# A change to a kernel

A Trainium2 kernel in Tile. Each change is traced through the code before it is run; then its result is given, and at the end why.

## The inputs

From the reference program:

~~~python
D_MODEL = 1024
BATCH = 1
SEQ = 512
DEPTH = 4
N_MIXERS = 3
RMS_EPS = 1e-6
LN_EPS = 1e-5
CONV_WIDTH = 3
SGU_CHUNK = 128
SGU_HALF = 2 * D_MODEL
SGU_GROUPS = 8
SGU_GROUP_DIM = SGU_HALF // SGU_GROUPS
RET_HEADS = 4
RET_QK_DIM = D_MODEL // RET_HEADS
RET_V_DIM = 2 * D_MODEL // RET_HEADS
RET_CHUNK = 128
ROPE_BASE = 10000.0
D_FF = -(-8 * D_MODEL // (3 * 256)) * 256
N_CONV = (DEPTH + 2) // 3
N_SGU = (DEPTH + 1) // 3
N_RET = DEPTH // 3
kernel_name = "hybrid_conv_sgu_retention_trunk"
_drawn_inputs = setup_inputs
def setup_inputs(seed: int = 0) -> dict:
    key = jax.random.key(seed)
    ks = jax.random.split(key, 20)
    f32 = jnp.float32
    nrm = lambda k, shape, scale: jax.random.normal(k, shape, f32) * scale
    D = D_MODEL
    return {
        "x": nrm(ks[0], (BATCH, SEQ, D), 1.0),
        "norm_mix_g": 1.0 + nrm(ks[1], (DEPTH, D), 0.01),
        "norm_ffn_g": 1.0 + nrm(ks[2], (DEPTH, D), 0.01),
        "final_norm_g": 1.0 + nrm(ks[3], (D,), 0.01),
        "conv_w_in": nrm(ks[4], (N_CONV, D, 3 * D), D ** -0.5),
        "conv_w": nrm(ks[5], (N_CONV, CONV_WIDTH, D), CONV_WIDTH ** -0.5),
        "conv_w_out": nrm(ks[6], (N_CONV, D, D), D ** -0.5),
        "sgu_w_in": nrm(ks[7], (N_SGU, D, 2 * SGU_HALF), D ** -0.5),
        "sgu_ln_g": 1.0 + nrm(ks[8], (N_SGU, SGU_HALF), 0.01),
        "sgu_ln_b": nrm(ks[9], (N_SGU, SGU_HALF), 0.01),
        "sgu_w_s": nrm(ks[10], (N_SGU, SGU_GROUPS, SGU_CHUNK, SGU_CHUNK), SGU_CHUNK ** -0.5),
        "sgu_b_s": 1.0 + nrm(ks[11], (N_SGU, SGU_GROUPS, SGU_CHUNK), 0.1),
        "sgu_w_out": nrm(ks[12], (N_SGU, SGU_HALF, D), SGU_HALF ** -0.5),
        "ret_w_in": nrm(ks[13], (N_RET, D, 6 * D), D ** -0.5),
        "ret_w_out": nrm(ks[14], (N_RET, 2 * D, D), (2 * D) ** -0.5),
        "ffn_w_gate": nrm(ks[15], (DEPTH, D, D_FF), D ** -0.5),
        "ffn_w_up": nrm(ks[16], (DEPTH, D, D_FF), D ** -0.5),
        "ffn_w_down": nrm(ks[17], (DEPTH, D_FF, D), D_FF ** -0.5),
    }
def setup_inputs(seed=0):
    import zlib
    import numpy as np
    out = dict(_drawn_inputs(seed))
    spreads = {}
    factors = {'norm_ffn_g': 4.336,
     'final_norm_g': 36.062,
     'sgu_ln_g': 64.0,
     'sgu_ln_b': 64.0,
     'sgu_b_s': 7.499}
    for name, (base, spread) in spreads.items():
        noise = np.random.default_rng([zlib.crc32(name.encode()), seed]).standard_normal(out[name].shape)
        drawn = base * np.exp(spread * noise) if base else spread * noise
        out[name] = __import__('jax').numpy.asarray(drawn.astype(out[name].dtype))
    for name, factor in factors.items():
        out[name] = (out[name] * factor).astype(out[name].dtype)
    return out
~~~

## The kernel

This version passes the check below.

~~~python
import math
from contextlib import ExitStack, contextmanager
from functools import partial
import numpy as np
import concourse.bacc as bacc
import concourse.bass as bass
import concourse.tile as tile
from concourse import mybir
from concourse.bass_utils import run_bass_kernel_spmd
F32 = mybir.dt.float32
F32R = mybir.dt.float32r
AF = mybir.ActivationFunctionType
ALU = mybir.AluOpType
PSUM = bass.MemoryType.PSUM
P = 128
D = 1024
T = 512
DEPTH = 4
NB = D // P
NT = T // P
FF = 2816
NF = FF // P
H = T // 2
FF_PARTS = ((0, 2), (2, 5), (5, 8), (8, 11))
SGU = 2048
GROUPS = 8
HEADS = 4
QK = 256
VD = 512
RMS_EPS = 1e-6
LN_EPS = 1e-5
AHEAD = 2
class Kernel:
    def __init__(self, ctx, tc, a):
        self.tc, self.nc, self.a = tc, tc.nc, a
        pool = lambda name, bufs, **kw: ctx.enter_context(tc.tile_pool(name=name, bufs=bufs, **kw))
        self.const = pool("const", 1)
        self.xp = pool("xp", 1)
        self.opp = pool("opp", 16)
        self.raw = pool("raw", 4)
        self.wp = pool("wp", 4)
        self.tmp = pool("tmp", 3)
        self.mcp = pool("mcp", 4)
        self.small = pool("small", 1)
        self.mm = pool("mm", 6, space=PSUM)
        self.aux = pool("aux", 2, space=PSUM)
        self.chunks, self.ready, self.next = [], {}, 0
        self.late = None
    @contextmanager
    def dense(self):
        with (
            self.tc.tile_pool(name="w7", bufs=4, reuse_waits="tile") as self.w7,
            self.tc.tile_pool(name="sums", bufs=2, reuse_waits="tile") as self.sums,
            self.tc.tile_pool(name="hid", bufs=6, reuse_waits="tile") as self.hid,
            self.tc.tile_pool(name="rp", bufs=1, reuse_waits="tile") as self.rp,
        ):
            yield
    @contextmanager
    def mixed(self):
        with self.tc.tile_pool(name="blk", bufs=30, reuse_waits="tile") as self.blk:
            yield
    def block(self, name, dt=F32):
        return self.blk.tile([P, T], dt, tag="blk", name=name)
    def pair(self, name, dt=F32R):
        return self.opp.tile([P, 2 * T], dt, tag="op", name=name)
    def temp(self, name, width=2 * T):
        return self.tmp.tile([P, width], F32, tag="tmp", name=name)
    def acc(self, name):
        return self.mm.tile([P, T], F32, tag="mm", name=name)
    def plan(self, src, nk, width):
        self.chunks.append((src, nk, width))
    def plan7(self, src):
        self.chunks.append((src, 0, 0))
    def prepare(self, i):
        nc = self.nc
        src, nk, width = self.chunks[i]
        if nk == 0:
            return self.prepare7(i)
        n = nk * width
        raw = self.raw.tile([P, n], F32, tag="raw", name=f"raw{i}")
        nc.sync.dma_start(raw, src)
        h = self.wp.tile([P, n], F32R, tag="h", name=f"wh{i}")
        nc.scalar.copy(h, raw)
        l = self.wp.tile([P, n], F32R, tag="l", name=f"wl{i}")
        nc.vector.tensor_sub(l, raw, h.bitcast(F32))
        return (h.rearrange("p (k m) -> p k m", k=nk), l.rearrange("p (k m) -> p k m", k=nk))
    def prepare7(self, i):
        nc = self.nc
        src = self.chunks[i][0]
        out = [[] for _ in range(8)]
        for half in range(2):
            raw = self.raw.tile([P, NB // 4, 4, P], F32, tag="raw", name=f"raw{i}{half}")
            nc.sync.dma_start(raw, src[half])
            sums = self.sums.tile([P, NB // 4, 4, P], F32, tag="sums", name=f"sums{i}{half}")
            a11, a12, a22, a21 = (raw[:, :, j] for j in range(4))
            s1, s2, s3, s4 = (sums[:, :, j] for j in range(4))
            nc.gpsimd.tensor_add(s1, a21, a22)
            nc.gpsimd.tensor_sub(s2, s1, a11)
            nc.gpsimd.tensor_sub(s4, a12, s2)
            nc.vector.tensor_sub(s3, a11, a21)
            for x, n, first, pool in ((raw, 3, 0, self.w7), (sums, 4, 3, self.wp)):
                h, l = (pool.tile([P, NB // 4, n, P], F32R, tag=part, name=f"w{part}{i}{half}{n}") for part in "hl")
                self.split(x[:, :, :n], h, l)
                for j in range(n):
                    out[first + j] += [(h[:, k, j], l[:, k, j]) for k in range(NB // 4)]
        return out
    def weights(self):
        i = self.next
        for j in range(i, min(i + AHEAD, len(self.chunks))):
            if j not in self.ready and (self.chunks[j][1] or self.chunks[i][1] == 0 or j == i):
                self.ready[j] = self.prepare(j)
        self.next += 1
        return self.ready.pop(i)
    def split(self, src, h, l):
        self.nc.scalar.copy(h, src)
        self.nc.vector.tensor_sub(l, src, h.bitcast(F32))
    def split_block(self, src, name):
        h, l = self.block(name + "h", F32R), self.block(name + "l", F32R)
        self.split(src, h, l)
        return h, l
    def product(self, ps, terms, first=True, last=True, more=False):
        nc = self.nc
        seq = []
        for lh, ll, rh, rl in terms[:-1]:
            seq += [(lh, rh), (lh, rl)]
        seq += [(ll, rh) for lh, ll, rh, rl in terms[:-1]]
        lh, ll, rh, rl = terms[-1]
        seq += [(lh, rh), (lh, rl), (ll, rh)]
        for i, (x, y) in enumerate(seq):
            nc.tensor.matmul(
                ps, x, y, start=first and i == 0, stop=last and i == len(seq) - 1, skip_group_check=more
            )
    def columns(self, name, acts):
        ps = self.acc(name)
        nk = 0
        while nk < len(acts):
            h, l = self.weights()
            n = h.shape[1]
            self.product(
                ps,
                [(h[:, k], l[:, k], acts[nk + k][0], acts[nk + k][1]) for k in range(n)],
                nk == 0,
                nk + n == len(acts),
            )
            nk += n
        return ps
    def columns7(self, name, then):
        nc = self.nc
        w = self.weights()
        c1, c5, c2 = (self.acc(name + n)[:, :H] for n in "152")
        m1, u2, u3, m5 = (self.mcp.tile([P, H], F32, tag="mc", name=name + "m") for i in range(4))
        xs, xt = self.xs, self.xt
        def part(ps, slot, op, at, first):
            at = slice(at * H, (at + 1) * H)
            self.product(
                ps,
                [(*w[slot][k], o[0][:, at], o[1][:, at]) for k, o in enumerate(op)],
                first,
                more=not first,
            )
        y = self.temp(name + "y")
        part(c1, 0, xs, 1, True)
        nc.scalar.copy(m1, c1)
        part(c5, 3, xt, 0, True)
        nc.scalar.copy(m5, c5)
        self.finish()
        part(c1, 4, xt, 1, False)
        nc.scalar.copy(u2, c1)
        part(c2, 1, xs, 3, True)
        nc.vector.tensor_add(y[:, H : 2 * H], c2, m1)
        part(c5, 6, xs, 2, False)
        nc.vector.tensor_add(y[:, :H], c5, u2)
        part(c1, 5, xt, 2, False)
        nc.scalar.copy(u3, c1)
        nc.vector.tensor_add(y[:, 2 * H : 3 * H], m5, u3)
        def end():
            part(c1, 2, xt, 3, False)
            then(y, c1)
        self.late = end
    def finish(self):
        end, self.late = self.late, None
        if end:
            end()
    def rows(self, name, acts):
        out = [self.acc(f"{name}{c}") for c in range(NT)]
        nk = 0
        while nk < len(acts):
            h, l = self.weights()
            n = h.shape[1]
            for c in range(NT):
                t = slice(c * P, (c + 1) * P)
                self.product(
                    out[c],
                    [(acts[nk + k][0][:, t], acts[nk + k][1][:, t], h[:, k], l[:, k]) for k in range(n)],
                    nk == 0,
                    nk + n == len(acts),
                )
            nk += n
        return out
    def squares(self, src):
        nc = self.nc
        sq = self.temp("sq")
        nc.scalar.activation(sq, src, AF.Square)
        if self.sum is None:
            self.sum = self.small.tile([P, T], F32, tag="sum", name="sum", bufs=1)
            nc.gpsimd.tensor_scalar_add(sq[:, T:], sq[:, T:], RMS_EPS * D / P)
            nc.gpsimd.tensor_add(self.sum, sq[:, :T], sq[:, T:])
        else:
            nc.gpsimd.tensor_add(self.sum, self.sum, sq[:, :T])
            nc.gpsimd.tensor_add(self.sum, self.sum, sq[:, T:])
    def rsqrt(self, ps, out, t):
        nc = self.nc
        nc.scalar.sqrt(out, ps)
        nc.vector.reciprocal(out, out)
        nc.vector.tensor_mul(t, out, out)
        nc.vector.scalar_tensor_tensor(t, t, -0.5, ps, ALU.mult, ALU.mult)
        nc.vector.scalar_tensor_tensor(out, t, 1.5, out, ALU.add, ALU.mult)
    def scale_of(self, total, mean, r, t, parts=1):
        ps = self.aux.tile([P, T], F32, tag="aux", name="scale")
        self.nc.tensor.matmul(ps, mean, total, start=True, stop=True)
        for i in range(parts):
            s = slice(i * T // parts, (i + 1) * T // parts)
            self.rsqrt(ps[:, s], r[:, s], t[:, s])
        return r
    def scale_twice(self):
        r = self.rp.tile([P, 2 * T], F32, tag="r", name="r")
        self.scale_of(self.sum, self.mean_d, r[:, :T], r[:, T:])
        self.nc.scalar.copy(r[:, T:], r[:, :T])
        return r
    def scale_of_tokens(self, total, name):
        nc = self.nc
        ps = self.aux.tile([P, NT], F32, tag="aux", name=name + "ps")
        for c in range(NT):
            nc.tensor.matmul(ps[:, c : c + 1], total[:, c * P : (c + 1) * P], self.mean_d[:, :1], start=True, stop=True)
        r = self.small.tile([P, NT], F32, tag="rtok", name=name)
        t = self.small.tile([P, NT], F32, tag="rt", name=name + "t")
        self.rsqrt(ps, r, t)
        return r
    def operand(self, k, g, seven):
        nc = self.nc
        x = self.x[k]
        h, l = self.pair(f"xh{k}"), self.pair(f"xl{k}")
        gm = lambda b: self.gain[:, g * NB + 2 * k + b : g * NB + 2 * k + b + 1]
        self.xs[k] = (h, l)
        if not seven:
            for b in range(2):
                s = slice(b * T, (b + 1) * T)
                nc.scalar.mul(h[:, s], x[:, s], gm(b))
                nc.vector.scalar_tensor_tensor(l[:, s], x[:, s], gm(b), h[:, s].bitcast(F32), ALU.mult, ALU.subtract)
            return
        xg, xt = self.temp("xg"), self.temp("xt")
        for b in range(2):
            nc.scalar.mul(xg[:, b * T : (b + 1) * T], x[:, b * T : (b + 1) * T], gm(b))
        q = lambda t, i: t[:, i * H : (i + 1) * H]
        b12, b11, b22, b21 = (q(xg, i) for i in range(4))
        t1, t2, t3, t4 = (q(xt, i) for i in range(4))
        nc.vector.tensor_sub(t1, b12, b11)
        nc.gpsimd.tensor_sub(t2, b22, t1)
        nc.vector.tensor_sub(t3, b22, b12)
        nc.gpsimd.tensor_sub(t4, b21, t2)
        self.split(xg, h, l)
        th, tl = self.pair(f"th{k}"), self.pair(f"tl{k}")
        self.split(xt, th, tl)
        self.xt[k] = (th, tl)
    def blocks(self):
        return [(h[:, s], l[:, s]) for h, l in self.xs for s in (slice(0, T), slice(T, 2 * T))]
    def leave(self, acts, g, seven=False, final=True):
        nc = self.nc
        if final:
            self.xs, self.xt, self.sum = [None] * (NB // 2), [None] * (NB // 2), None
        self.finish()
        for m in range(NB):
            ps = self.columns("out", acts)
            x = self.x[m // 2]
            s = slice(m % 2 * T, (m % 2 + 1) * T)
            nc.vector.tensor_add(x[:, s], ps, x[:, s])
            if final and m % 2:
                if g is not None:
                    self.operand(m // 2, g, seven)
                self.squares(x)
    def times(self, out, y, c, f):
        nc = self.nc
        n = 3 * H
        nc.vector.tensor_mul(out[:, :n], y[:, :n], f[:, :n])
        nc.vector.tensor_mul(out[:, n:], c, f[:, n:])
    def ffn(self, i, g, seven):
        nc = self.nc
        self.r = None
        for lo, hi in FF_PARTS:
            hid = []
            gate = []
            def gated(y, c):
                if self.r is None:
                    self.r = self.scale_twice()
                self.times(y, y, c, self.r)
                nc.scalar.activation(y, y, AF.Silu)
                nc.vector.tensor_mul(y, y, self.r)
                gate.append(y)
            def upped(y, c):
                self.times(y, y, c, gate.pop())
                h = self.hid.tile([P, 2 * T], F32R, tag="hid", name="hidh")
                l = self.hid.tile([P, 2 * T], F32R, tag="hid", name="hidl")
                self.split(y, h, l)
                hid.extend([(h[:, :T], l[:, :T]), (h[:, T:], l[:, T:])])
            for m in range(lo, hi):
                self.columns7("pg", gated)
                self.columns7("pu", upped)
            self.leave(hid, g, seven, hi == NF // 2)
    def conv(self, j, g, seven):
        nc = self.nc
        self.r = None
        cw = self.conv_w
        for half in range(2):
            acts, got = [], []
            def kept(y, c):
                got.append((y, c))
                if len(got) == 1 and self.r:
                    scaled()
            def scaled():
                (y, c) = got[0]
                self.times(y, y, c, self.r)
                nc.gpsimd.tensor_mul(y, y, self.r)
            def mixed(m, yb, cb):
                if self.r is None:
                    self.r = self.scale_twice()
                    scaled()
                r = self.r
                (yc, _), (yz, cz) = got
                got.clear()
                tap = lambda b, k: cw[:, (j * NB + 2 * m + b) * 3 + k : (j * NB + 2 * m + b) * 3 + k + 1]
                self.times(yc, yz, cz, yc)
                o = yz
                for b in range(2):
                    s = b * T
                    nc.scalar.mul(o[:, s : s + T], yc[:, s : s + T], tap(b, 2))
                    for k in (1, 0):
                        d = 2 - k
                        nc.vector.scalar_tensor_tensor(
                            o[:, s + d : s + T], yc[:, s : s + T - d], tap(b, k), o[:, s + d : s + T], ALU.mult, ALU.add
                        )
                nc.gpsimd.tensor_mul(o, o, r)
                self.times(yb, yb, cb, o)
                h = self.hid.tile([P, 2 * T], F32R, tag="hid", name="yh")
                l = self.hid.tile([P, 2 * T], F32R, tag="hid", name="yl")
                self.split(yb, h, l)
                acts.extend([(h[:, :T], l[:, :T]), (h[:, T:], l[:, T:])])
            for m in range(half * NB // 4, (half + 1) * NB // 4):
                self.columns7("pc", kept)
                self.columns7("pz", kept)
                self.columns7("pb", partial(mixed, m))
            self.leave(acts, g, seven, half == 1)
    def sgu(self, j, g, seven):
        nc, a = self.nc, self.a
        cg = SGU // T
        acts = self.blocks()
        v, rt = [], None
        stats = self.small.tile([P, NT, cg, 6], F32, tag="stats", name="stats")
        for q in range(cg):
            ps = self.rows("pv", acts)
            if rt is None:
                rt = self.scale_of_tokens(self.sum, "rt")
                r = self.scale_of(self.sum, self.mean_d, self.block("r"), self.temp("rs", T))
            v.append([])
            for c in range(NT):
                if c % 2 == 0:
                    two = self.pair("v", F32)
                t = two[:, c % 2 * T : (c % 2 + 1) * T]
                nc.scalar.activation(t, ps[c], AF.Gelu, scale=rt[:, c : c + 1])
                nc.vector.bn_stats(stats[:, c, q], t)
                v[q].append(t)
        mv = self.small.tile([P, NT, 2], F32, tag="mv", name="mv")
        for c in range(NT):
            nc.vector.bn_aggr(mv[:, c], stats[:, c])
        rstd = self.small.tile([P, NT], F32, tag="rstd", name="rstd")
        t = self.small.tile([P, NT], F32, tag="rt", name="rstdt")
        nc.vector.tensor_scalar(mv[:, :, 1], mv[:, :, 1], LN_EPS, None, ALU.add)
        self.rsqrt(mv[:, :, 1], rstd, t)
        for q in range(cg):
            gb = self.temp("gb")
            lg, lb = gb[:, :T], gb[:, T:]
            s = slice(q * T, (q + 1) * T)
            nc.sync.dma_start(lg, a["sgu_ln_g"][j, s].partition_broadcast(P))
            nc.sync.dma_start(lb, a["sgu_ln_b"][j, s].partition_broadcast(P))
            for c in range(NT):
                t = v[q][c]
                nc.vector.tensor_scalar(t, t, mv[:, c, 0:1], rstd[:, c : c + 1], ALU.subtract, ALU.mult)
                nc.gpsimd.tensor_mul(t, t, lg)
                nc.gpsimd.tensor_add(t, t, lb)
        ws, bs = [], []
        for k in range(2):
            w = self.block("ws")
            w4 = w.rearrange("p (g t) -> p g t", t=P)
            nc.sync.dma_start(w4, a["sgu_w_s"][j, :, 4 * k : 4 * k + 4, :])
            nc.gpsimd.affine_select(
                w4, w4, pattern=[[0, 4], [1, P]], compare_op=ALU.is_ge, fill=0.0, base=0, channel_multiplier=-1
            )
            ws.append(w)
            b = self.block("bs")
            nc.sync.dma_start(b, a["sgu_b_s"][j].rearrange("g t -> (g t)")[k * T : (k + 1) * T].partition_broadcast(P))
            bs.append(b)
        for half in range(2):
            us = []
            for m in range(half * NB, half * NB + NB):
                ps = self.columns("pu", acts)
                u = self.temp("u", T)
                nc.vector.tensor_mul(u, ps, r)
                nc.scalar.activation(u, u, AF.Gelu)
                grp = m * P // (SGU // GROUPS)
                at = slice((grp % 4) * P, (grp % 4 + 1) * P)
                col = slice((m % 4) * P, (m % 4 + 1) * P)
                ps = self.acc("ps")
                for c in range(NT):
                    nc.tensor.matmul(
                        ps[:, c * P : (c + 1) * P], v[m // 4][c][:, col], ws[grp // 4][:, at], start=True, stop=True
                    )
                s = self.temp("s", T)
                nc.vector.tensor_add(
                    s.rearrange("p (c t) -> p c t", c=NT),
                    ps.rearrange("p (c t) -> p c t", c=NT),
                    bs[grp // 4][:, at].unsqueeze(1).broadcast_to([P, NT, P]),
                )
                nc.vector.tensor_mul(s, s, u)
                us.append(self.split_block(s, "us"))
            self.leave(us, g, seven, half == 1)
    def retention(self, j, g, seven):
        nc, a = self.nc, self.a
        acts = self.blocks()
        cs = self.pair("cs", F32)
        cos, sin = cs[:, :T], cs[:, T:]
        rr = self.pair("rr", F32)
        nc.sync.dma_start(cos, a["cos"])
        nc.sync.dma_start(sin, a["sin"])
        mean_v = self.block("mean_v")[:, :P]
        nc.gpsimd.memset(mean_v, 1.0 / VD)
        r = rt = None
        y = None
        for hd in range(HEADS):
            rot = []
            for which in ("q", "k"):
                p1 = self.columns(which + "1", acts)
                if r is None:
                    r = self.scale_of(self.sum, self.mean_d, rr[:, :T], rr[:, T:])
                    rt = self.scale_of_tokens(self.sum, "rt")
                    nc.vector.tensor_mul(cos, cos, r)
                    nc.vector.tensor_mul(sin, sin, r)
                p2 = self.columns(which + "2", acts)
                t13, t24 = self.pair("t13", F32), self.temp("t24")
                t1, t3, t2, t4 = t13[:, :T], t13[:, T:], t24[:, :T], t24[:, T:]
                nc.vector.tensor_mul(t1, p1, cos)
                nc.vector.tensor_mul(t2, p2, sin)
                nc.vector.tensor_sub(t1, t1, t2)
                nc.vector.tensor_mul(t3, p2, cos)
                nc.vector.tensor_mul(t4, p1, sin)
                nc.vector.tensor_add(t3, t3, t4)
                h, l = self.pair(which + "h"), self.pair(which + "l")
                self.split(t13, h, l)
                rot.append([(t13[:, s], h[:, s], l[:, s]) for s in (slice(0, T), slice(T, 2 * T))])
            q, k = rot
            pv = self.rows("pv", acts)
            v = []
            for c in range(NT):
                t = self.block("v") if c == NT - 1 else self.temp("v", T)
                nc.scalar.mul(t, pv[c], rt[:, c : c + 1])
                v.append(t if c == NT - 1 else self.split_block(t, "v"))
            dec = self.block("dec")
            nc.sync.dma_start(dec, a["decay"][hd])
            sc = []
            for c in range(NT):
                n = T - c * P
                ps = self.acc("ps")
                key, qry = slice(c * P, (c + 1) * P), slice(c * P, T)
                if c < NT - 1:
                    self.product(
                        ps[:, :n],
                        [(k[b][1][:, key], k[b][2][:, key], q[b][1][:, qry], q[b][2][:, qry]) for b in range(2)],
                    )
                    t = self.temp("s", T)
                else:
                    for b in range(2):
                        nc.tensor.matmul(ps[:, :n], k[b][0][:, key], q[b][0][:, qry], start=b == 0, stop=b == 1)
                    t = self.block("s")
                nc.vector.tensor_mul(t[:, :n], ps[:, :n], dec[:, :n])
                if c < NT - 1:
                    h, l = self.block("sh", F32R), self.block("sl", F32R)
                    nc.scalar.copy(h[:, :n], t[:, :n])
                    nc.vector.tensor_sub(l[:, :n], t[:, :n], h[:, :n].bitcast(F32))
                    sc.append((h, l))
                else:
                    sc.append(t)
            gate = []
            for e in range(VD // P):
                gate.append(self.gate(acts, r))
                if e < VD // P - 2:
                    continue
                for f in range(3) if e == VD // P - 2 else [3]:
                    ps = self.acc("po")
                    col = slice(f * P, (f + 1) * P)
                    for c in range(NT - 1):
                        n = T - c * P
                        self.product(
                            ps[:, c * P :],
                            [(v[c][0][:, col], v[c][1][:, col], sc[c][0][:, :n], sc[c][1][:, :n])],
                            c == 0,
                            False,
                        )
                    nc.tensor.matmul(ps[:, T - P :], v[-1][:, col], sc[-1][:, :P], start=False, stop=True)
                    if f == 0:
                        osum = self.block("osum")
                        nc.scalar.activation(osum, ps, AF.Square)
                        nc.gpsimd.tensor_scalar_add(osum, osum, RMS_EPS * VD / P)
                    else:
                        sq = self.temp("osq", T)
                        nc.scalar.activation(sq, ps, AF.Square)
                        nc.gpsimd.tensor_add(osum, osum, sq)
                    nc.vector.tensor_mul(gate[f], ps, gate[f])
            if y:
                self.leave(y, g, seven, False)
            y = []
            ro = self.scale_of(osum, mean_v, rr[:, T:], self.temp("rs", T))
            for e in range(VD // P):
                nc.vector.tensor_mul(gate[e], gate[e], ro)
                y.append(self.split_block(gate[e], "y"))
        self.leave(y, g, seven)
    def gate(self, acts, r):
        ps = self.columns("pg", acts)
        t = self.block("gate")
        self.nc.vector.tensor_mul(t, ps, r)
        self.nc.scalar.activation(t, t, AF.Silu)
        return t
    def run(self):
        nc, a = self.nc, self.a
        for i in range(DEPTH):
            j, kind = divmod(i, 3)
            if kind == 0:
                for half in range(2):
                    for m in range(half * NB // 4, (half + 1) * NB // 4):
                        for part in (1, 2, 0):
                            self.plan7(a["conv_w_in"][j, part * NB // 2 + m])
                    for m in range(NB):
                        self.plan(a["conv_w_out"][j, m, half], NB // 2, P)
            elif kind == 1:
                for q in range(4):
                    for c in range(4):
                        self.plan(a["sgu_w_v"][j, q, c], 2, T)
                for half in range(2):
                    for m in range(half * NB, half * NB + NB):
                        self.plan(a["sgu_w_u"][j, m], NB, P)
                    for m in range(NB):
                        self.plan(a["sgu_w_out"][j, m, half], NB, P)
            else:
                for hd in range(HEADS):
                    for base in (0, NB):
                        for b in range(2):
                            self.plan(a["ret_w_qk"][j, base + 2 * hd + b], NB, P)
                    for c in range(4):
                        self.plan(a["ret_w_v"][j, hd, c], 2, T)
                    for e in range(4):
                        self.plan(a["ret_w_g"][j, 4 * hd + e], NB, P)
                    if hd:
                        for m in range(NB):
                            self.plan(a["ret_w_out"][j, m, hd - 1], VD // P, P)
                for m in range(NB):
                    self.plan(a["ret_w_out"][j, m, HEADS - 1], VD // P, P)
            for lo, hi in FF_PARTS:
                for m in range(lo, hi):
                    self.plan7(a["ffn_w_gate"][i, m])
                    self.plan7(a["ffn_w_up"][i, m])
                for m in range(NB):
                    self.plan(a["ffn_w_down"][i, m][:, 2 * lo * P : 2 * hi * P], 2 * (hi - lo), P)
        half = NB // 2
        self.x = [self.xp.tile([P, 2 * T], F32, name=f"x{k}") for k in range(half)]
        self.xs, self.xt, self.sum = [None] * half, [None] * half, None
        self.gain = self.const.tile([P, (2 * DEPTH + 1) * NB], F32, name="gain")
        self.conv_w = self.const.tile([P, 2 * NB * 3], F32, name="conv_w")
        for k in range(half):
            nc.scalar.dma_start(
                self.x[k].rearrange("p (b t) -> p b t", b=2),
                a["x"][2 * k * P : 2 * (k + 1) * P, :].rearrange("(b p) t -> p b t", b=2),
            )
            if k == 0:
                nc.scalar.dma_start(self.gain, a["gain"])
        nc.scalar.dma_start(self.conv_w, a["conv_w"])
        self.mean_d = self.const.tile([P, P], F32, name="mean_d")
        nc.gpsimd.memset(self.mean_d, 1.0 / D)
        for k in range(half):
            self.operand(k, 0, True)
        for k in range(half):
            self.squares(self.x[k])
        with self.dense():
            self.conv(0, 1, True)
            self.ffn(0, 2, False)
        with self.mixed():
            self.sgu(0, 3, True)
        with self.dense():
            self.ffn(1, 4, False)
        with self.mixed():
            self.retention(0, 5, True)
        with self.dense():
            self.ffn(2, 6, True)
            self.conv(1, 7, True)
            self.ffn(3, None, False)
        two = self.temp("r")
        r = self.scale_of(self.sum, self.mean_d, two[:, :T], two[:, T:], 2)
        for m in range(NB):
            gm = self.gain[:, 2 * DEPTH * NB + m : 2 * DEPTH * NB + m + 1]
            o = self.temp("fin", T)
            x = self.x[m // 2][:, m % 2 * T : (m % 2 + 1) * T]
            nc.vector.scalar_tensor_tensor(o, x, gm, r, ALU.mult, ALU.mult)
            nc.sync.dma_start(a["out"][m * P : (m + 1) * P, :], o)
def columns_by_two(w):
    n, k, m = w.shape
    w = w.reshape(n, 2, k // (4 * P), 2, P, m // (2 * P), 2, P).transpose(0, 5, 1, 4, 2, 6, 3, 7)
    return np.ascontiguousarray(w.reshape(n, m // (2 * P), 2, P, k // (4 * P), 4, P)[..., [0, 1, 3, 2], :])
def columns_first(w, parts=1):
    n, k, m = w.shape
    w = w.reshape(n, parts, k // P // parts, P, m // P, P).transpose(0, 4, 1, 3, 2, 5)
    w = w.reshape(n, m // P, parts, P, k // parts)
    return np.ascontiguousarray(w[:, :, 0] if parts == 1 else w)
def rows_first(w):
    n, k, m = w.shape
    w = w.reshape(n, k // (2 * P), 2, P, m // T, T).transpose(0, 4, 1, 3, 2, 5)
    return np.ascontiguousarray(w.reshape(n, m // T, k // (2 * P), P, 2 * T))
def tables():
    f = np.float32
    half = QK // 2
    inv = (f(10000.0) ** (-(np.arange(half, dtype=f) / f(half)))).astype(f)
    ang = np.arange(T, dtype=f)[None, :] * inv[:, None]
    lg = np.log(1.0 - 2.0 ** (-5.0 - np.arange(HEADS, dtype=np.float64)))
    diff = np.arange(T)[None, :] - np.arange(P)[:, None]
    dec = np.where(diff[None] >= 0, np.exp(np.maximum(diff, 0)[None] * lg[:, None, None]), 0.0) * QK**-0.5
    return np.cos(ang).astype(f), np.sin(ang).astype(f), dec.astype(f)
def by_partition(v):
    v = np.asarray(v)
    return np.ascontiguousarray(v.reshape(-1, P).T)
def kernel(**inputs):
    i = {k: np.asarray(v) for k, v in inputs.items()}
    cos, sin, dec = tables()
    gain = np.concatenate(
        [np.stack([i["norm_mix_g"], i["norm_ffn_g"]], 1).reshape(2 * DEPTH, D), i["final_norm_g"][None]]
    )
    cw = i["conv_w"].transpose(0, 2, 1).reshape(2, NB, P, 3).transpose(2, 0, 1, 3).reshape(P, -1)
    ret = i["ret_w_in"]
    arrays = {
        "x": np.ascontiguousarray(i["x"][0].T),
        "gain": by_partition(gain),
        "conv_w": np.ascontiguousarray(cw),
        "conv_w_in": columns_by_two(i["conv_w_in"]),
        "conv_w_out": columns_first(i["conv_w_out"], 2),
        "sgu_w_u": columns_first(i["sgu_w_in"][:, :, :SGU]),
        "sgu_w_v": rows_first(i["sgu_w_in"][:, :, SGU:]),
        "sgu_ln_g": i["sgu_ln_g"],
        "sgu_ln_b": i["sgu_ln_b"],
        "sgu_w_s": np.ascontiguousarray(i["sgu_w_s"].transpose(0, 3, 1, 2)),
        "sgu_b_s": i["sgu_b_s"],
        "sgu_w_out": columns_first(i["sgu_w_out"], 2),
        "ret_w_qk": columns_first(ret[:, :, : 2 * D]),
        "ret_w_v": rows_first(ret[:, :, 2 * D : 4 * D]),
        "ret_w_g": columns_first(ret[:, :, 4 * D :]),
        "ret_w_out": columns_first(i["ret_w_out"], 4),
        "ffn_w_gate": columns_by_two(i["ffn_w_gate"]),
        "ffn_w_up": columns_by_two(i["ffn_w_up"]),
        "ffn_w_down": columns_first(i["ffn_w_down"]),
        "cos": cos,
        "sin": sin,
        "decay": dec,
    }
    nc = bacc.Bacc("TRN2", target_bir_lowering=False, num_devices=1)
    aps, feed = {}, {}
    for name, v in arrays.items():
        feed[f"in_{name}"] = v
        aps[name] = nc.dram_tensor(f"in_{name}", v.shape, mybir.dt.from_np(v.dtype), kind="ExternalInput").ap()
    aps["out"] = nc.dram_tensor("out", (D, T), F32, kind="ExternalOutput").ap()
    with tile.TileContext(nc) as tc, ExitStack() as ctx:
        Kernel(ctx, tc, aps).run()
    res = run_bass_kernel_spmd(nc, [feed], core_ids=[0])
    return np.ascontiguousarray(np.asarray(res.results[0]["out"]).T)[None]
~~~

## The check

Each version is built for the chip and then run in the instruction-level simulator with its race detector on. The run must end, and the outputs must be finite and agree with the reference within bounds. A version can fail by a data race, a semaphore race, a deadlock, NaN or inf, wrong values, a read of memory that it has not written, or a refusal by the build. The simulator fills memory that was never written with NaN and refuses most reads of bytes that still belong to an earlier tile. Tile gives a tile its slot at its first write; tiles of one tag take their slots in the order in which the code first writes them, while other ready work may be reordered; a deadlock over slots is found when the kernel is built. The race detector takes semaphore waits and drains, with what follows from them, as order. Queue order serves between TensorE's matmuls and transposes, except in the row-tile case below; on another engine it does not order a compute instruction's write after an earlier compute instruction's read, whatever the distance. It also counts as data races, when nothing orders them, two engines on one PSUM bank and 32-partition quadrant, reads included; two matmuls from different row tiles of one tiling mode into one bank and quadrant; and two Pool instructions in which different Q7 cores both read or both write the same 16 partitions, the cores being counted from each operand's start partition. A wait on an engine's compute instruction covers its earlier compute instructions. Most reads of SBUF or PSUM bytes last written under another tensor's name are refused, padding included.

## Change 1, to the kernel above

~~~diff
--- before.py
+++ after.py
@@ -43,7 +43,8 @@
         self.mcp = pool("mcp", 4)
         self.small = pool("small", 1)
         self.mm = pool("mm", 6, space=PSUM)
-        self.aux = pool("aux", 2, space=PSUM)
+        self.aux = pool("aux", 1, space=PSUM)
+        self.rps = pool("rps", 1, space=PSUM)
         self.chunks, self.ready, self.next = [], {}, 0
         self.late = None
     @contextmanager
@@ -52,12 +53,11 @@
             self.tc.tile_pool(name="w7", bufs=4, reuse_waits="tile") as self.w7,
             self.tc.tile_pool(name="sums", bufs=2, reuse_waits="tile") as self.sums,
             self.tc.tile_pool(name="hid", bufs=6, reuse_waits="tile") as self.hid,
-            self.tc.tile_pool(name="rp", bufs=1, reuse_waits="tile") as self.rp,
         ):
             yield
     @contextmanager
     def mixed(self):
-        with self.tc.tile_pool(name="blk", bufs=30, reuse_waits="tile") as self.blk:
+        with self.tc.tile_pool(name="blk", bufs=29, reuse_waits="tile") as self.blk:
             yield
     def block(self, name, dt=F32):
         return self.blk.tile([P, T], dt, tag="blk", name=name)
@@ -95,9 +95,9 @@
             a11, a12, a22, a21 = (raw[:, :, j] for j in range(4))
             s1, s2, s3, s4 = (sums[:, :, j] for j in range(4))
             nc.gpsimd.tensor_add(s1, a21, a22)
-            nc.gpsimd.tensor_sub(s2, s1, a11)
-            nc.gpsimd.tensor_sub(s4, a12, s2)
-            nc.vector.tensor_sub(s3, a11, a21)
+            nc.vector.tensor_sub(s2, s1, a11)
+            nc.vector.tensor_sub(s4, a12, s2)
+            nc.gpsimd.tensor_sub(s3, a11, a21)
             for x, n, first, pool in ((raw, 3, 0, self.w7), (sums, 4, 3, self.wp)):
                 h, l = (pool.tile([P, NB // 4, n, P], F32R, tag=part, name=f"w{part}{i}{half}{n}") for part in "hl")
                 self.split(x[:, :, :n], h, l)
@@ -148,7 +148,7 @@
         nc = self.nc
         w = self.weights()
         c1, c5, c2 = (self.acc(name + n)[:, :H] for n in "152")
-        m1, u2, u3, m5 = (self.mcp.tile([P, H], F32, tag="mc", name=name + "m") for i in range(4))
+        m1, u2, m5 = (self.mcp.tile([P, H], F32, tag="mc", name=name + "m") for i in range(3))
         xs, xt = self.xs, self.xt
         def part(ps, slot, op, at, first):
             at = slice(at * H, (at + 1) * H)
@@ -171,8 +171,7 @@
         part(c5, 6, xs, 2, False)
         nc.vector.tensor_add(y[:, :H], c5, u2)
         part(c1, 5, xt, 2, False)
-        nc.scalar.copy(u3, c1)
-        nc.vector.tensor_add(y[:, 2 * H : 3 * H], m5, u3)
+        nc.vector.tensor_add(y[:, 2 * H : 3 * H], c1, m5)
         def end():
             part(c1, 2, xt, 3, False)
             then(y, c1)
@@ -222,11 +221,14 @@
             s = slice(i * T // parts, (i + 1) * T // parts)
             self.rsqrt(ps[:, s], r[:, s], t[:, s])
         return r
-    def scale_twice(self):
-        r = self.rp.tile([P, 2 * T], F32, tag="r", name="r")
-        self.scale_of(self.sum, self.mean_d, r[:, :T], r[:, T:])
-        self.nc.scalar.copy(r[:, T:], r[:, :T])
-        return r
+    def scale_in_psum(self):
+        t = self.temp("rs")
+        r = self.scale_of(self.sum, self.mean_d, t[:, :T], t[:, T:])
+        ps = self.rps.tile([P, T], F32, tag="r", name="rps")
+        self.nc.scalar.copy(ps, r)
+        r2 = self.small.tile([P, H], F32, tag="r2", name="r2")
+        self.nc.vector.tensor_copy(r2, r[:, H:])
+        return ps, r2
     def scale_of_tokens(self, total, name):
         nc = self.nc
         ps = self.aux.tile([P, NT], F32, tag="aux", name=name + "ps")
@@ -283,6 +285,15 @@
         n = 3 * H
         nc.vector.tensor_mul(out[:, :n], y[:, :n], f[:, :n])
         nc.vector.tensor_mul(out[:, n:], c, f[:, n:])
+    def normed(self, y, c):
+        nc = self.nc
+        r, r2 = self.r
+        nc.vector.tensor_mul(y[:, :T], y[:, :T], r)
+        nc.vector.tensor_mul(y[:, T : T + H], y[:, T : T + H], r[:, :H])
+        nc.vector.tensor_mul(y[:, T + H :], c, r2)
+    def normed_again(self, y):
+        y = y.rearrange("p (b t) -> p b t", b=2)
+        self.nc.vector.tensor_mul(y, y, self.r[0].unsqueeze(1).broadcast_to([P, 2, T]))
     def ffn(self, i, g, seven):
         nc = self.nc
         self.r = None
@@ -291,10 +302,10 @@
             gate = []
             def gated(y, c):
                 if self.r is None:
-                    self.r = self.scale_twice()
-                self.times(y, y, c, self.r)
+                    self.r = self.scale_in_psum()
+                self.normed(y, c)
                 nc.scalar.activation(y, y, AF.Silu)
-                nc.vector.tensor_mul(y, y, self.r)
+                self.normed_again(y)
                 gate.append(y)
             def upped(y, c):
                 self.times(y, y, c, gate.pop())
@@ -318,13 +329,12 @@
                     scaled()
             def scaled():
                 (y, c) = got[0]
-                self.times(y, y, c, self.r)
-                nc.gpsimd.tensor_mul(y, y, self.r)
+                self.normed(y, c)
+                self.normed_again(y)
             def mixed(m, yb, cb):
                 if self.r is None:
-                    self.r = self.scale_twice()
+                    self.r = self.scale_in_psum()
                     scaled()
-                r = self.r
                 (yc, _), (yz, cz) = got
                 got.clear()
                 tap = lambda b, k: cw[:, (j * NB + 2 * m + b) * 3 + k : (j * NB + 2 * m + b) * 3 + k + 1]
@@ -338,7 +348,7 @@
                         nc.vector.scalar_tensor_tensor(
                             o[:, s + d : s + T], yc[:, s : s + T - d], tap(b, k), o[:, s + d : s + T], ALU.mult, ALU.add
                         )
-                nc.gpsimd.tensor_mul(o, o, r)
+                self.normed_again(o)
                 self.times(yb, yb, cb, o)
                 h = self.hid.tile([P, 2 * T], F32R, tag="hid", name="yh")
                 l = self.hid.tile([P, 2 * T], F32R, tag="hid", name="yl")
~~~

### Trace

1. The diff, hunk by hunk.
- Pools: `aux` drops from 2 PSUM buffers to 1, and `rps` arrives with 1.
- `dense`: the pool `rp` (tag "r", [P, 1024] F32, 4 KiB a partition) goes. `mixed`: `blk` falls from 30 to 29.
- `prepare7`: s2 and s4 move to VectorE, s3 moves to Pool.
- `columns7`: `u3` is dropped; the third quarter of y becomes `tensor_add(y[:, 2 * H : 3 * H], c1, m5)`. Tag "mc" gets 3 tiles a call instead of 4.
- `scale_twice` becomes `scale_in_psum`: a tile of tag "tmp", a PSUM tile of tag "r", a [P, 256] tile of tag "r2" in `small`.
- `normed` and `normed_again` are new, reading the PSUM scale.
- `ffn` and `conv` call them; two Pool multiplies by r become VectorE ones.

2. PSUM space. `mm` holds 6 banks ([P, 512] F32 is 2 KiB, one bank each), `aux` 1 and `rps` 1. The total is 8, which is what the Trainium skill's PSUM page gives per partition. It fits.

3. SBUF space. While `dense` is open, 4 KiB of `rp` is removed and `r2` adds 1 KiB. While `mixed` is open, `blk` loses 2 KiB and `r2` adds 1 KiB. Both totals shrink.

4. `prepare7`. s2 on VectorE reads s1, which Pool wrote, and a11, which DMA wrote; s4 reads s2 on the same engine; s3 on Pool reads a11 and a21. Every dependence goes through a tile, so Tile places the waits. All operands lie in SBUF on 128 partitions from partition 0, so VectorE's two inputs start in one quadrant. `self.split(x[:, :, :n], h, l)` for `sums` reads all four after their writes. This closes.

5. The `c1` read. `part(c1, 5, xt, 2, False)` ends in TensorE; then VectorE reads c1 (PSUM) and m5 (SBUF). Only one tensor input comes from PSUM. m5 was copied from c5 before the later accumulation into c5, so its value is what the earlier sum used. `part(c1, 2, xt, 3, False)` in `end` writes c1 afterwards and waits on that read. The sum equals the old `m5 + u3`.

6. Operands of the new methods. `normed` multiplies `y[:, :T]` (SBUF) by `r` (PSUM), then `y[:, T : T + H]` by `r[:, :H]`, then `c` (PSUM) by `r2` (SBUF). The last is why `r2` exists: c and r both in PSUM would make two PSUM inputs, which VectorE cannot read. Its four quarters get r[:H], r[H:], r[:H], r[H:], as the doubled r gave. `normed_again` reads y in SBUF and the PSUM scale broadcast over 2; again one PSUM input. Pool no longer multiplies by r, and Pool could not have read PSUM. ScalarE writes `ps` as F32, a 4-byte type. All legal.

7. Truth tests. `if len(got) == 1 and self.r:` now tests a non-empty tuple, which is true; `self.r is None` still works before the first scale.

8. Lifetime of `aux` with one buffer. In `sgu`, `scale_of_tokens` writes its ps, `self.rsqrt(ps, r, t)` reads it to the end, then `scale_of` takes the slot. In `retention` the order is reversed, and again each ps is read out inside its own call. No holder waits on its successor. `rps`: the scale of `conv(0)` is last read in its last `mixed`, run by the `self.finish()` in `leave`; the `ffn` scale is written only afterwards. This closes too.

9. Tag "tmp". The old scale kept r and its scratch in `rp`: `self.scale_of(self.sum, self.mean_d, r[:, :T], r[:, T:])`. The new one takes `t = self.temp("rs")`, from `self.tmp = pool("tmp", 3)`. Does a slot remain free when this runs?
In `ffn`, `gated` runs first from the `finish()` in the first `pu` call. Only the `pg` y is live: the `pu` y is created by `y = self.temp(name + "y")` before the `part` calls, but `finish()` precedes its first write. So y(pg) and rs are live, 2 of 3. No trouble there.

10. In `conv(0)`, half 0, m = 0, by hand. The earlier tmp tiles (xg, xt, sq) end with the preparatory code, and all their readers are free to run.
- `columns7("pc", kept)`: y(pc) is first written, taking one slot. Its `end` is kept in `self.late`.
- `columns7("pz", kept)`: `finish()` runs pc's `end`, and `kept` appends (y(pc), c1). `len(got) == 1`, but `self.r` is None, so nothing is scaled. Then y(pz) is written, the second slot.
- `columns7("pb", ...)`: `finish()` appends (y(pz), c1). Then y(pb) is written, the third slot.
- m = 1, `columns7("pc", kept)`: `finish()` runs pb's `end`, hence `mixed(0, yb, cb)`. `self.r is None`, so `scale_in_psum` runs, and its `temp("rs")` is the fourth tile of the tag since y(pc).

11. Can any of the three be released before rs is first written? The first write of rs is `nc.scalar.sqrt(out, ps)` in `rsqrt`, with out = `t[:, :T]`. After it in code, y(pc) is read by `scaled()`, in `self.normed(y, c)`, whose factors are copied out of rs. y(pz) is read by `self.times(yc, yz, cz, yc)`, which needs the scaled yc, and is then rewritten as `o`. y(pb) is read by `self.times(yb, yb, cb, o)`, after `self.normed_again(o)`.
So every holder's last access needs r, and r needs a slot that a holder must give up. The oldest, y(pc), still waits for `normed`, which reads `rps` and `r2`, both copied from rs. That is a cycle over slots.

12. Could the order be escaped? Tiles of one tag are first written in code order, and all three y writes precede the call, so rs cannot be placed before them. `kept` cannot make the scale earlier, since it only tests `self.r`. The sum is ready early, but the tile is asked for only in `mixed`. The count is fixed and does not depend on timing. In the old code `rp` supplied r, so the three y tiles filled exactly three slots and nothing else was asked for before y(pc) was released.

13. Remaining places. Later m in `conv` use the existing r and add no temp. `conv(1)` repeats step 10. Whether 29 `blk` slots suffice for retention is met only after `conv(0)`; a shortage there would be the same kind of failure.

14. Weighing. Operands, PSUM banks and values hold. The certain fault is in the first layer: three live y tiles and a fourth tile on tag "tmp" with 3 slots, where the releases depend on the fourth tile. The forecast is a deadlock over slots, found when the kernel is built, ahead of any run.

Verdict before the run: it deadlocks (chance of passing: 3 in 100).

### Result

The version deadlocked.

~~~text
DeadlockException: Deadlock detected!
Tile rs_666 (needed by I-669, InstActivation from kernel.py::212) is waiting for a slot of tag 'tmp' of pool 'tmp' (bufs=3); all of that tag's slots are held by pby_500, pcy_258, pzy_373.
Tile wh503_756 (needed by I-758, InstTensorCopy from kernel.py::115) is waiting for a slot of tag 'h' of pool 'w7' (bufs=4); all of that tag's slots are held by wh303_471, wh313_486, wh403_598, wh413_613.
Tile raw8_1031 (needed by I-1032, InstDMACopy from kernel.py::81) is waiting for a slot of tag 'raw' of pool 'raw' (bufs=4); all of that tag's slots are held by raw50_749, raw51_764, raw6_880, raw7_1011.
Tile pz1_779 (needed by I-786, InstMatmult from kernel.py::130) is waiting for a slot of tag 'mm' of pool 'mm' (bufs=6); all of that tag's slots are held by pb1_494, pc1_252, pc1_621, pc2_623, pc5_622, pz1_367.
Tile wh6_882 (needed by I-883, InstTensorCopy from kernel.py::83) is waiting for a slot of tag 'h' of pool 'wp' (bufs=4); all of that tag's slots are held by wh404_602, wh414_617, wh504_760, wh514_775.
If the tiles on a line above must be live at the same time, raise bufs= for their tag or give some of them another tag.
  line 683, in kernel: with tile.TileContext(nc) as tc, ExitStack() as ctx:
~~~

## Trying a fix

Steps 10 and 11 found this: rs_666, first written at I-669, waits on tag 'tmp', whose 3 slots are held by pcy_258, pzy_373 and pby_500. The scale's scratch must leave that tag; 'hid' has six equally large slots and no tile then waiting on the scale.

~~~diff
--- before.py
+++ after.py
@@ -223,5 +223,5 @@
         return r
     def scale_in_psum(self):
-        t = self.temp("rs")
+        t = self.hid.tile([P, 2 * T], F32, tag="hid", name="rs")
         r = self.scale_of(self.sum, self.mean_d, t[:, :T], t[:, T:])
         ps = self.rps.tile([P, T], F32, tag="r", name="rps")
~~~

In `conv` and `ffn`, every earlier `hid` tile is read by matmuls that precede the scale in code, so a slot comes free; the two copies release it before new `hidh` or `yh` tiles depend on it. SBUF totals stay unchanged. Retention peaks at 28 `blk` tiles with `dec` released: 1 `mean_v`, 8 old `y`, 7 `v`, 7 scores, 4 gates, `osum`; 29 suffice. An unseen hazard in the PSUM reads remains the main risk. Chance of passing: 88 in 100.

The patched version passed the check.

The run confirms that moving rs to "hid" ends the deadlock over slots and that 29 `blk` slots suffice; the patched version was not run on a chip. The patch cures the fault for the check and keeps the whole change. It gives up little: rs occupies one of the six `hid` slots until the copies into `ps` and `r2` have read it.

## Why change 1 failed

By the check's description a tile gets its slot at its first write, and tiles of one tag are first written in code order. A slot whose holder still needs the waiting tile's result can therefore never come free in time. Before the change `scale_twice` drew r and its scratch from `rp`, a pool of its own, so the three slots of "tmp" were enough for the three held results.

On a chip. The build stops while the instructions are being ordered, so no program exists and nothing reaches a chip.

The trace in hindsight. The forecast was right, and by the right cause; steps 10 and 11 decided it.

One loose phrase, false as it is worded, step 13: "Later m in `conv` use the existing r and add no temp". Each m makes three, one per `y = self.temp(name + "y")`; what is absent is a further rs. The finding is untouched.

Step 13 also left open "Whether 29 `blk` slots suffice for retention". The patched version keeps bufs=29 and passed, so that closes. It likewise keeps the single `aux` and `rps` buffers of steps 2 and 8, the engine moves of step 4 and the PSUM operands of step 6.

To carry over. When a change puts one more tile on a shared tag, count the tiles of that tag live at its first write, deferred callbacks included, and if they fill the slots, check whether any holder can be released without the new tile's result.
